# A change to a kernel

A Trainium2 kernel in raw Bass. Each change is traced through the code before it is run; then its result is given, and at the end why.

## The inputs

From the reference program:

~~~python
D_MODEL = 1024
BATCH = 1
SEQ = 512
DEPTH = 1
DEC_BATCH = 8
DEC_SEQ = 8
PAST_LEN = 2048
PAGE_SIZE = 128
HEAD_DIM = 64
D_ATTN = D_MODEL // 2
N_HEADS = D_ATTN // HEAD_DIM
N_KV_HEADS = N_HEADS // 4
GQA_GROUP = N_HEADS // N_KV_HEADS
KV_DIM = N_KV_HEADS * HEAD_DIM
N_BRANCH = 3
CMP_LEN = 32
CMP_STRIDE = 16
CMP_HIDDEN = HEAD_DIM
SEL_BLOCK = 64
N_SEL = 16
WINDOW = 512
ROT_DIM = HEAD_DIM // 4
ROPE_THETA = 500000.0
D_CONV = D_MODEL - D_ATTN
CONV_W = 3
D_MIX = D_ATTN + D_CONV
D_FF = ((8 * D_MODEL + 3 * 256 - 1) // (3 * 256)) * 256
N_IN = D_ATTN + 2 * N_BRANCH * KV_DIM + N_BRANCH * N_HEADS + 3 * D_CONV
Q_BLOCK = 64
EPS = 1e-6
NEG_INF = -1e30
SEL_BONUS = 1e3
kernel_name = 'hymba_nsa_shortconv_adaln_step'
~~~

The reference program's inputs, by name, type and shape:

~~~text
x_prompt: float32 [1, 512, 1024]
x_sample: float32 [8, 8, 1024]
cache_k_cmp: float32 [1, 160, 128, 2, 64]
cache_v_cmp: float32 [1, 160, 128, 2, 64]
cache_k_slc: float32 [1, 160, 128, 2, 64]
cache_v_slc: float32 [1, 160, 128, 2, 64]
state_k_win: float32 [1, 8, 512, 2, 64]
state_v_win: float32 [1, 8, 512, 2, 64]
state_conv: float32 [1, 8, 2, 512]
page_table: int32 [8, 16]
c_prompt: float32 [1, 1024]
c_sample: float32 [8, 1024]
w_ada: float32 [1, 1024, 6144]
b_ada: float32 [1, 6144]
ln1_g: float32 [1, 1024]
w_in: float32 [1, 1024, 2840]
q_norm_g: float32 [1, 64]
k_norm_g: float32 [1, 3, 64]
pe_cmp: float32 [1, 32, 64]
w_ck1: float32 [1, 2048, 64]
w_ck2: float32 [1, 64, 64]
w_cv1: float32 [1, 2048, 64]
w_cv2: float32 [1, 64, 64]
w_conv: float32 [1, 3, 512]
attn_out_g: float32 [1, 512]
conv_out_g: float32 [1, 512]
w_o: float32 [1, 1024, 1024]
ln2_g: float32 [1, 1024]
w_gu: float32 [1, 1024, 5632]
w_down: float32 [1, 2816, 1024]
~~~

## The kernel

This version passes the check below. Parts that the changes do not touch are left out, as marked.

~~~python
from contextlib import ExitStack
import concourse.bass as bass
import numpy as np
from concourse import mybir
ALU = mybir.AluOpType
ACT = mybir.ActivationFunctionType
AX = mybir.AxisListType.X
F32 = mybir.dt.float32
F32R = mybir.dt.float32r
I32 = mybir.dt.int32
U32 = mybir.dt.uint32
D = 1024
SEQ, NB, NQ = 512, 8, 8
TS = NB * NQ
TOK = SEQ + TS
HALF = TOK // 2
HD, NH, NKV, G = 64, 8, 2, 4
# ... lines 18 to 23 left out
NFT = NF // 128
NC1 = 30
NSEL_FREE = 13
LIFT, TIE = 2.0 ** 64, 1e-30
EPS = 1e-6
NEG = -1e30
QS = HD ** -0.5
WR = 4
CR = 4
TM = [128, 128, 128, 128, TS]
WIDE = TOK + TS
DN_ORDER = (4, 0, 1, 2, 3)
DN_KC = ((0, 1, 2, 3, 4, 5), (4, 3, 2, 1, 0, 5))
KEPT = NFT + 6
TQ, TKC, TVC, TKS, TVS, TKW, TVW, TG, TEND = 0, 512, 640, 768, 896, 1024, 1152, 1280, 1304
# ... lines 39 to 45 stand in the diff
HEADS_AT_ONCE = (4, 2, 1, 1)
STEPS = [(t, br, tuple(range(i, i + HEADS_AT_ONCE[t]))) for t in range(4) for br in range(2) for i in range(0, G, HEADS_AT_ONCE[t])]
NST = len(STEPS)
FIRST = [[s for s in range(NST) if STEPS[s][0] == t][0] for t in range(4)] + [NST]
# ... lines 50 to 60 stand in the diff
CONV_SCALE, SAMPLE_OUT, SAMPLE_SQUARE, ADA_ROWS, MOD_TURN, MOD_COLS, GATES, ROOT = 8, 9, 13, 14, 17, 18, 17, 22
def constants():
    c = np.zeros((128, C_END), np.float32)
    p = np.arange(128)
    c[:, C_ID:C_ID + 128] = np.eye(128)
    inv = np.float32(500000.0) ** (-np.arange(8, dtype=np.float32) * np.float32(2.0) / np.float32(16))
    def cs(pos):
        ang = pos.astype(np.float32)[:, None] * inv[None, :]
        return np.concatenate([np.cos(ang), np.sin(ang)], 1)
    for t in range(5):
        c[:, C_ROPE + 16 * t:C_ROPE + 16 * t + 16] = cs(t * 128 + p if t < 4 else PAST + p % NQ)
    c[:, C_ROPEC:C_ROPEC + 16] = cs(p * 16 + 31)
    c[:, C_CAUS + 384:C_CAUS + 512] = np.where(p[None, :] <= p[:, None], 0, NEG)
# ... lines 74 to 80 left out
    for gp in range(4):
# ... lines 82 to 92 left out
def plan_banks():
    start, ring, wide, low_ring, extra = [], [], [], [], []
# ... lines 95 to 111 left out
    for n in range(3):
        for m in range(4):
            ring += [("cv", n, m, h) for h in range(2)]
            if n == 2:
                if m < 2:
                    ring += [("xt", 16 + m, i) for i in range(4)]
                if m in (1, 2):
                    ring.append(("pre", 15 + m))
                if m == 0:
                    ring += [("qT", g) for g in range(4)] + [("kct", 0)]
                if m == 1:
                    ring.append(("cS", 0))
                if m in (2, 3):
                    ring.append(("cmp", 14 + m))
                if m == 2:
                    ring.append(("cPT", 0))
                if m == 3:
                    ring.append(("imp", 0))
    ring += [("kct", 1), ("ulast",), ("kTn",)]
    pairs = len(ring)
    def turned(gp, c):
        return [("T", gp, c, b) for b in range(2)]
    ring += turned(0, 0) + [("yss", 0)] + turned(0, 1) + [("yss", 1)]
    wide += [("cO", 0)]
    for gp in range(4):
        more = gp < 3
        ring += [("S", gp, 0)] + turned(gp, 2) + [("S", gp, 1)]
        ring += [("cS", gp + 1)] * more
        ring += turned(gp, 3) + [("S", gp, 2)] + turned(gp, 4) + [("kct", 2)] * (gp == 0) + [("S", gp, 3)]
        ring += [("cPT", gp + 1)] * more
        ring += [("S", gp, 4), ("Sn", gp)]
# ... lines 143 to 154 stand in the diff
            low_ring += [("pcPT", CMP_TURN[s], hh) for hh in range(2)]
        if s in Q_TURN:
            low_ring.append(("qP", Q_TURN[s]))
        if LAG <= s < NST + LAG:
            low_ring += [("pPT", s - LAG, k) for k in range(2)]
        if s in CMP_SCORE:
            low_ring += [("pcS", CMP_SCORE[s], k) for k in range(2)]
        if s in OUT_SUM:
            low_ring.append(("ss", OUT_SUM[s]))
        if s == MOD_TURN:
            low_ring.append(("mod", 1))
    wide += [("pO", t) for t in range(4)]
    extra += [("ada", 2), ("ada", 1)]
    before = len(ring)
    ring += [("wo", 0, 0), ("wo", 0, 1), ("oT", 4), ("ss", 3)]
    ring += [("wo", 0, t) for t in range(2, 5)]
    for t in range(6):
        if t < 5:
            ring.append(("wo", 1, t))
        if t == 5:
            ring += [("gu", 0, x, 0) for x in range(2)]
        if t:
            ring += [("hT", t - 1, h) for h in range(2)]
    for i, h in GU_ORDER[1:]:
        ring += [("gu", i, x, h) for x in range(2)]
    ring += [("dn", n, t) for n in range(2) for t in DN_ORDER]
    at, used = {}, [0] * 8
    for keys, banks in ((start, (0, 1, 2, 3, 4, 5, 7)), ([("ada", 0)], (6,)), ([("cmp", 15)], (7,)),
                        ([("in", n, t) for n in range(3) for t in range(5)], range(8)),
                        (ring[:pairs], (0, 1, 2, 3, 4, 5)), (ring[pairs:before], (0, 1, 2, 3, 4)),
                        (low_ring, (0, 1, 2, 3, 4)), (extra, (5,)),
                        (ring[before:], (0, 1, 2, 3, 4, 5)), (wide, (6, 7))):
        for i, k in enumerate(keys):
# ... lines 188 to 200 left out
def decoder_kernel(nc, a, o):
    at = plan_banks()
    chunks = plan_weights()
    chunk_of = {k: i for i, (k, _) in enumerate(chunks)}
    with ExitStack() as ctx:
        place = {}
        def sb(name, cols, dt=F32, parts=128):
            place[name] = -(-nc.sbuf_base // 32) * 32
            return ctx.enter_context(nc.sbuf_tensor(name, [parts, cols], dt))
# ... lines 210 to 217 left out
        cst = sb("cst", C_END)
        hbuf = sb("hbuf", 8 * TOK)
        hT = hbuf[:, :].rearrange("p (k n) -> p k n", k=8)
        kTc = hbuf[:, 0:2048].rearrange("p (b s n) -> p b s n", b=2, s=2)
        pT = hbuf[:, 2048:4096].rearrange("p (s n) -> p s n", s=16)
        pTn = hbuf[0:TS, 4096:4352].rearrange("p (x n) -> p x n", x=2)
        ppT = [hbuf[:, c:c + 512].rearrange("p (k n) -> p k n", k=4) for c in (0, 512, 3072, 3584)]
        ppTc = hbuf[0:PNC, 1024:2048].rearrange("p (h n) -> p h n", h=8)
        proj = sb("proj", 5 * TEND)
        pj = proj[:, :].rearrange("p (t n) -> p t n", t=5)
        xs = proj[:, 0:5 * D].rearrange("p (t n) -> p t n", t=5)
        wring = sb("wring", WR * 2048)
        wch = wring[:, :].rearrange("p (r k n) -> p r k n", r=WR, k=4)
        arena = sb("arena", NFT * TOK)
# ... lines 232 to 235 left out
        late = arena[:, CR * 2048:NFT * TOK]
        hcT = late[:, 0:4 * TOK].rearrange("p (f n) -> p f n", f=4)
        ssb, wsb = late[:, 0:2112], late[:, 2112:2688]
        pTw = late[:, 2688:3200].rearrange("p (s n) -> p s n", s=4)
        x1t = late[:, 2688:3712].rearrange("p (s n) -> p s n", s=2)
        osm = late[0:TS, 0:1536].rearrange("p (h c n) -> p h c n", h=8, c=3)
        otmp, sqo = late[:, 1536:2048], late[:, 2048:2560]
        ulr = pj[TS:TS + 18, 4, 0:512]
        uvT = sb("uvT", 4 * TOK)
# ... lines 245 to 249 left out
        crow, scrow = hbuf[0:9, 2 * D:3 * D], hbuf[0:9, D:2 * D]
        ptf = hbuf[0:NB, 0:128]
        sgb = uvT[:, 0:2 * TOK].rearrange("p (s n) -> p s n", s=2)
        yt = uvT[:, 2 * TOK:2 * TOK + 1024].rearrange("p (s n) -> p s n", s=2)
        mem = sb("mem", 4 * TOK + 2048 + 7168)
        vTt = mem[:, 0:4 * TOK]
        vT = vTt.rearrange("p (f n) -> p f n", f=4)
        att = mem[:, 4 * TOK + 2048:]
        w1v = att[:, 0:2048].rearrange("p (x j r h) -> p x j r h", x=2, j=8, r=2)
        gbc = att[:, 5120:7168].rearrange("p (s n) -> p s n", s=2)
        rk1, yrs = att[:, 2048:2948], att[:, 4864:5440]
        kTn = att[:, 3584:3712].rearrange("p (x n) -> p x n", x=2)
        kcT = [att[:, c:c + 128] for c in (4096, 4224, 4352, 4480, 4608, 4736, 3712, 3840, 3968)]
        kcm = att[:, 4864:6016].rearrange("p (b n) -> p b n", b=9)
        vcm = att[:, 6016:7168].rearrange("p (b n) -> p b n", b=9)
        nrm_room = [(att[:, 4096:4608], att[:, 4608:4864]), (uvT[:, 2088:2216], uvT[:, 2216:2280])]
        xcmp = [z.rearrange("p (j k c) -> p j k c", j=8, k=2) for z in
                (uvT[:, 0:2048], vTt[:, 0:2048], uvT[:, 0:512], uvT[:, 512:1024])]
        arows = sb("arows", 1536)
# ... lines 269 to 277 stand in the diff
        cT = sb("cT", 256)
        stT = sb("stT", 64)
        modt = sb("modt", 288)
        mod = modt[:, :].rearrange("p (l x k b) -> p l x k b", l=2, x=2, k=8)
        gains = sb("gains", 256)
        ulast = sb("ulast", 72)
        gat = sb("gat", 120)
        gate = gat[:, :].rearrange("p (t h c) -> p t h c", t=5, h=8)
# ... lines 286 to 292 stand in the diff
        half = slv[:, 0:2 * NC].rearrange("p (k n) -> p k n", k=2)
        slu = slv[:, 256:256 + 2 * NC].rearrange("p (k n) -> p k n", k=2)
        orows = uvT[:, 0:4 * 192]
        orow = orows[:, :].rearrange("p (g c n) -> p g c n", g=4, c=3)
        pti = sb("pti", 16, I32, parts=NB)[:, :]
        idx = sb("idx", 8, U32)
        idh = sb("idh", 16, U32)
        pebt = sb("pebt", 2, parts=64)
        pct = sb("pct", 8 * PNC)
        pcp = pct[:, :].rearrange("p (h n) -> p h n", h=8)
        epst = sb("epst", 1)
        ident = cst[:, C_ID:C_ID + 128]
        ws = pairs_at("ws", mem, 0, 8192)[:, :].rearrange("p (s x n) -> p s x n", s=2, x=2)
        hhi = pairs_at("hhi", hbuf, 0, 8 * TOK)[:, :].rearrange("p (k n) -> p k n", k=8)
        ws1 = [[pairs_at(f"ws1_{i}_{x}", z, c0, 2048)[:, :] for x, (z, c0) in enumerate(places)]
               for i, places in enumerate((((arena, 4096), (arena, 6144)), ((mem, 4 * TOK + 4096), (arena, 0))))]
        h1hi = [z[:, WIDE * k:WIDE * k + WIDE] for n, z in
                [(n, pairs_at(f"h1hi_{i}", z, c0, n * WIDE)) for i, (n, z, c0) in enumerate(
# ... lines 311 to 317 left out
        dn_hi = [pairs_at(f"dn_hi{i}", z, c0, 4 * WIDE)[:, :].rearrange("p (k n) -> p k n", k=4)
                 for i, (z, c0) in enumerate(((hbuf, 0), (cst, C_ROPE)))]
        dn_lo = [[(k0, n, pairs_at(f"dn_lo{i}_{k0}", z, c0, n * SEQ)[:, :].rearrange("p (k n) -> p k n", k=n))
                  for k0, n, z, c0 in places]
                 for i, places in enumerate((((0, 4, hbuf, 4 * WIDE),), ((0, 2, mem, 8192), (2, 2, proj, 5 * D))))]
        first_hi = [pairs_at(f"first_hi{k}", z, c0, WIDE)[:, :].rearrange("p (k n) -> p k n", k=1)
                    for k, (z, c0) in enumerate(((arows, 0), (uvT, 2 * TOK)))] + [dn_hi[0][:, k:k + 1] for k in (2, 3)]
        first_lo = [pairs_at(f"first_lo{k}", z, c0, SEQ)[:, :].rearrange("p (k n) -> p k n", k=1)
                    for k, (z, c0) in enumerate(((arows, WIDE), (selb, 0)))] + [dn_lo[0][0][2][:, k:k + 1] for k in (2, 3)]
        in_tail, dn_tail = selb[0:TS, :], sgb[0:TS, 0, 0:512]
        qP = [z[:, t] for z in [pairs_at(f"qP{i}", tile, c0, 2048)[:, :].rearrange("p (t y g n) -> p t y g n", t=2, y=2, g=4)
                                for i, (tile, c0) in enumerate(((mem, 4 * TOK + 2048), (arena, 0)))] for t in range(2)]
        kP = [pairs_at(f"kP{y}", tile, c0, 1024)[:, :].rearrange("p (x n) -> p x n", x=2)
              for y, (tile, c0) in enumerate(((mem, 4 * TOK + 2048 + 2560), (arena, 4096)))]
        kcP = pairs_at("kcP", sb("kcP_room", 64), 0, 64)[:, :].rearrange("p (y n) -> p y n", y=2)
# ... lines 333 to 347 left out
        (cleared, scrow_ready, x_square, x_root, xn_ready, hT_ready, u_end_ready, y_ready, y_square, y_inv,
# ... lines 349 to 352 left out
         h1_hi, halves_ready, first_high, first_low, ada_read, kp_high, kp_low, qp_high, in_tail_ready, dn_tail_ready) = (sem(n) for n in (
# ... lines 354 to 357 left out
            "h1_hi halves_ready first_high first_low ada_read kp_high kp_low qp_high in_tail_ready dn_tail_ready").split())
        def ps(key):
            return bank[at[key][0]]
        def want_free(eng, key):
            b, n = at[key]
            if n:
                eng.wait_ge(bank_free[b], n)
        def want_filled(eng, key):
            b, n = at[key]
            eng.wait_ge(bank_filled[b], n + 1)
        def want_emptied(eng, key):
            b, n = at[key]
            eng.wait_ge(bank_free[b], n + 1)
        def fills(ins, key):
            ins.then_inc(bank_filled[at[key][0]], 1)
# ... lines 373 to 393 left out
        def high(copy, dst, src):
            return copy(dst, src)
# ... lines 396 to 453 left out
        def probs(s, k, j):
            w = 128 * (STEPS[s][0] + 1)
            return psb[(2 * s + k) % 8][:, w * j:w * j + w]
        def column(s, k, j):
            return 8 * (s % 4) + k * len(STEPS[s][2]) + j
        block = ctx.enter_context(nc.Block())
        @block.sync
        def _(sp):
# ... lines 462 to 464 left out
            def load(i):
# ... lines 466 to 506 left out
                if kind == "wo" and kh == 0:
                    for k in range(NKV):
# ... lines 509 to 584 left out
            for b in range(NB):
                sp.dma_start(late[NQ * b:NQ * b + NQ, 0:1536].rearrange("q (h n) -> q h n", h=8),
# ... lines 587 to 592 left out
            for n in range(2):
                for i, t in enumerate(DN_ORDER):
# ... lines 595 to 600 left out
        def _(pool):
# ... lines 602 to 620 left out
            for i, (name, b, last) in enumerate(caches):
                if i >= CR:
                    want_filled(pool, caches[i - CR][2])
                if i == 2:
                    hidden_load(0)
                    hidden_load(1)
                    for x, w in enumerate(("w_ck2", "w_cv2")):
# ... lines 628 to 667 left out
            for s in range(NST):
                t, br, gs = STEPS[s]
                pool.wait_ge(p_recip, s + 1)
                for k in range(NKV):
                    for j, g in enumerate(gs):
                        c, h, z = column(s, k, j), G * k + g, probs(s, k, j)
                        pool.tensor_scalar(z, z, pinv[:, c:c + 1], gate[:, t, h, 1 + br:2 + br], ALU.mult, ALU.mult).then_inc(p_scaled, 1)
                if s == GATES:
                    want_filled(pool, ("pS", GATES, 0))
# ... lines 677 to 691 left out
        def spread_chunks(copy, u, i, n):
            key = ("xt", u, i)
            for k in range(2):
                ins = copy(xcmp[u % 2 + (0 if u < 16 else 2)][64 * (i % 2):64 * (i % 2) + 64, 4 * (i // 2):4 * (i // 2) + 4, k, 0:n],
# ... lines 696 to 698 left out
        def _(act):
# ... lines 700 to 706 left out
            for name, n in (("ln1_g", 8), ("ln2_g", 8), ("attn_out_g", 4), ("conv_out_g", 4)):
                dst, src = rowb[r0:r0 + n, :], a[name].rearrange("l (k p) -> (l k) p", p=128)
                if name == "attn_out_g":
                    dst = dst.rearrange("g (k d) -> g k d", k=NKV)
                    src = a[name].rearrange("l (k g d) -> (l g) k d", k=NKV, g=G)
# ... lines 712 to 719 left out
            def spread(u):
                for i in (0, 2):
# ... lines 722 to 724 left out
                    spread_chunks(act.copy, u, i, CH if u < 16 else PCH)
            def second_chunks(u):
# ... lines 727 to 730 left out
                act.copy(half[:, :, 0:m], ps(("pre", u))[64:128, 0:2 * n].rearrange("p (k c) -> p k c", k=2)[:, :, 1:n]
# ... lines 732 to 738 left out
            def first_hidden(k):
                act.wait_ge(h1_mod, min(k + 1, 4))
                high(act.copy, h1hi[k][:, 0:TOK], hT[:, k]).then_inc(h1_hi, 1)
            def high_job1(j):
                if j >= 2:
                    job1_read(act, j - 2)
                for key, raw, hi, lo in job1_parts(j):
                    weights(act, key)
                    ins = high(act.copy, hi, raw)
# ... lines 748 to 753 left out
            def sample_tail(n):
# ... lines 755 to 758 left out
                act.copy(in_tail[:, 0:w], ps(("in", n, 4))[TS:2 * TS, 0:w]).then_inc(in_tail_ready, 1)
            spread(0)
            for u in range(16):
                if u < 15:
                    spread(u + 1)
                if 2 <= u <= 6:
# ... lines 765 to 768 left out
                    act.activation(hbuf[0:TM[t], 0:D], xs[0:TM[t], t, :], ACT.Square, accum_out=small[0:TM[t], t:t + 1]
# ... lines 770 to 780 left out
                for t in X_AT.get(u, ()):
                    want_filled(act, ("xT", t, 1))
                    frees(act.copy(hT[:, 4:8, 128 * t:128 * t + TM[t]],
# ... lines 784 to 798 left out
            for n in (0, 2):
# ... lines 800 to 805 left out
                for t in range(4):
# ... lines 807 to 811 left out
                    frees(act.copy(dst, src), ("in", n, t))
# ... lines 813 to 815 left out
            for m in range(4):
                if m == 2:
                    high_job1(8)
                for h in range(2):
                    want_filled(act, ("cv", 0, m, h))
                    frees(act.copy(hcT[:, m, HALF * h:HALF * h + HALF], ps(("cv", 0, m, h))[:, 0:HALF]), ("cv", 0, m, h))
            for j in range(9, 12):
                high_job1(j)
            def turned_blocks(i):
                want_filled(act, ("kct", i))
                nb, m = (4, NC) if i < 2 else (1, PNC)
                for b in range(4 * i, 4 * i + nb):
                    c0 = 128 * (b - 4 * i)
                    ins = act.copy(kcT[b][:, 0:m], ps(("kct", i))[:, c0:c0 + m])
# ... lines 830 to 833 left out
            def cmp_turned(gp):
# ... lines 835 to 837 left out
                frees(act.copy(ctb, ps(("cPT", gp))[0:NC, 0:128]), ("cPT", gp))
            def cmp_rows(gp):
                want_filled(act, ("cO", gp))
                for i in range(4):
                    r = slice(32 * i, 32 * i + 32)
                    ins = act.copy(orow[r, gp, 0, :], ps(("cO", gp))[r, 64 * (i % 2):64 * (i % 2) + 64])
# ... lines 844 to 858 left out
                    act.activation(gat[0:TS, 96:120], pj[0:TS, 4, TG:TEND], ACT.Exp, scale=-1.0).then_inc(gate_exp, 1)
                if m == 2:
                    second_chunks(17)
                    hidden(17)
                    cmp_turned(0)
            def key_part(gp, c):
                want_filled(act, ("T", gp, c, 0))
                if c >= 2:
                    want_filled(act, ("S", gp, c - 2))
                elif gp:
                    want_filled(act, ("S", gp - 1, c + 3))
                frees(act.copy(kTc[:, 0, c % 2, :], ps(("T", gp, c, 0))[:, :]), ("T", gp, c, 0))
# ... lines 871 to 876 stand in the diff
            frees(act.copy(ulr, ps(("ulast",))[0:18, :]), ("ulast",))
            for h in range(2):
                key_part(0, h)
                if h == 0:
                    nrm(2)
                want_filled(act, ("yss", h))
                frees(act.activation(yrs[:, HALF * h:HALF * h + HALF], ps(("yss", h))[:, 0:HALF], ACT.Sqrt,
                                     bias=epst[:, 0:1], scale=1.0 / 512), ("yss", h))
            for gp in range(4):
                more = gp < 3
                key_part(gp, 2)
                if more:
                    cmp_exp(gp + 1)
                key_part(gp, 3)
                key_part(gp, 4)
                if gp == 0:
                    turned_blocks(2)
                    want_emptied(act, ("kct", 2))
# ... lines 895 to 900 stand in the diff
                for i in (0, 2, 4):
                    want_filled(act, ("PT", gp, i))
                    dst = pTw if i == 4 else pT[:, 4 * i:4 * i + 4, :]
                    frees(act.copy(dst, ps(("PT", gp, i))[:, :].rearrange("p (s n) -> p s n", s=4)), ("PT", gp, i))
                if more:
# ... lines 906 to 918 stand in the diff
                act.activation(sqo, ps(("pO", t))[:, :], ACT.Square).then_inc(a_square, 1)
            for s in range(NST + LAG):
                if s < NST:
                    for k in range(NKV):
                        want_emptied(act, ("pS", s, k))
                        for j in range(len(STEPS[s][2])):
                            z, c = probs(s, k, j), column(s, k, j)
                            act.activation(z, z, ACT.Exp, bias=pmin[:, c:c + 1], scale=-1.0, accum_out=psum[:, c:c + 1]).then_inc(p_soft, 1)
                if s in CMP_TURN:
                    t = CMP_TURN[s]
                    for hh in range(2):
                        want_filled(act, ("pcPT", t, hh))
                        frees(act.copy(ppTc[:, 4 * hh:4 * hh + 4, :],
                                       ps(("pcPT", t, hh))[0:PNC, :].rearrange("p (h n) -> p h n", h=4)), ("pcPT", t, hh))
                if s in Q_TURN:
                    queries_high(Q_TURN[s])
                if s in OUT_COPY:
                    t = OUT_COPY[s]
                    want_filled(act, ("ss", t))
                    frees(act.copy(ssr[:, 128 * t:128 * t + 128], ps(("ss", t))[:, 0:128]), ("ss", t))
                if s >= LAG:
                    v = s - LAG
                    n = len(STEPS[v][2]) * (STEPS[v][0] + 1)
                    for k in range(NKV):
                        key = ("pPT", v, k)
                        want_filled(act, key)
                        frees(act.copy(ppT[(2 * v + k) % 4][:, 0:n, :], ps(key)[:, 0:128 * n].rearrange("p (k n) -> p k n", n=128)), key)
                if s in CMP_EXP:
                    cmp_prob(CMP_EXP[s])
# ... lines 948 to 959 left out
            def second_half(t):
# ... lines 961 to 967 left out
                for k0, n, z, _ in hlo_at[1:]:
                    ins = high(act.copy, hhi[:, k0:k0 + n, cols], z[:, :, cols])
                ins.then_inc(h_high, 1)
            def high_job(j):
# ... lines 972 to 974 left out
                for key, (raw, hi, lo) in zip(keys, job_parts(j)):
                    weights(act, key)
                    ins = high(act.copy, hi, raw)
# ... lines 978 to 980 left out
                elif j > NFT and j != KEPT:
# ... lines 982 to 987 left out
                    for raw, hi, lo in job_acts(j):
                        ins = high(act.copy, hi[:, :, 0:TOK], raw)
                    ins.then_inc(hi_ready, 1)
            def first_acts(k0, k1):
                for k in range(k0, k1):
# ... lines 993 to 995 left out
                    high(act.copy, hi[:, :, 0:TOK], raw).then_inc(first_high, 1)
            for t in range(6):
                if t < 5:
# ... lines 999 to 1001 left out
                    act.activation(late[0:TM[t], 0:D], xs[0:TM[t], t, :], ACT.Square, accum_out=small[0:TM[t], 16 + t:17 + t]
# ... lines 1003 to 1025 left out
            def down_tail(n):
# ... lines 1027 to 1029 left out
                act.copy(dn_tail, ps(("dn", n, 4))[TS:2 * TS, :]).then_inc(dn_tail_ready, 1)
# ... lines 1031 to 1037 left out
        def _(dve):
# ... lines 1039 to 1293 left out
            def cmp_select(gp):
                link(dve.tensor_reduce(sel32[:, 1:31], rk1.rearrange("p (j i) -> p j i", j=NC1), AX, ALU.add))
                link(dve.tensor_scalar(sel32[:, 1:31], sel32[:, 1:31], NSEL_FREE - 0.5, NEG, ALU.is_gt, ALU.mult))
                link(dve.tensor_copy(selb[:, 128 * gp:128 * gp + 128].rearrange("p (j c) -> p j c", j=32),
# ... lines 1298 to 1363 left out
            def scores(gp, c):
                key = ("S", gp, c)
                if c < 4:
                    m = selb[:, 128 * gp:128 * gp + 128].unsqueeze(1).to_broadcast([128, 4, 128])
# ... lines 1368 to 1372 left out
            def cmp_shifted(t):
                if t:
                    want_filled(dve, ("pcPT", t - 1, 1))
                mb = cst[:, C_CMB + PNC * t:C_CMB + PNC * (t + 1)].unsqueeze(1).to_broadcast([128, 4, PNC])
                for k in range(NKV):
                    key = ("pcS", t, k)
                    want_filled(dve, key)
                    frees(dve.tensor_tensor(pcp[:, 4 * k:4 * k + 4, :],
                                            ps(key)[:, 0:128].rearrange("p (h n) -> p h n", h=4)[:, :, 0:PNC], mb, ALU.add), key)
                    want_emptied(dve, key)
                link(dve.tensor_reduce(small[:, 160:168], pcp, AX, ALU.max))
                dve.tensor_tensor(pcp, pcp, small[:, 160:168].unsqueeze(2).to_broadcast([128, 8, PNC]), ALU.subtract
                                  ).then_inc(p_in, 1)
            def cmp_normed(t):
                dve.wait_ge(p_exp, t + 1)
                m01 = cst[:, C_CM01 + PNC * t:C_CM01 + PNC * (t + 1)].unsqueeze(1).to_broadcast([128, 8, PNC])
                link(dve.tensor_tensor(pcp, pcp, m01, ALU.mult))
                link(dve.tensor_reduce(small[:, 160:168], pcp, AX, ALU.add))
                link(dve.tensor_scalar(small[:, 160:168], small[:, 160:168], 1e-30, None, ALU.max))
                link(dve.reciprocal(small[:, 160:168], small[:, 160:168]))
                link(dve.tensor_tensor(small[:, 160:168], small[:, 160:168], gate[:, t, :, 0], ALU.mult))
                dve.tensor_tensor(pcp, pcp, small[:, 160:168].unsqueeze(2).to_broadcast([128, 8, PNC]), ALU.mult
                                  ).then_inc(p_prob, 1)
            def keys_low():
                dve.wait_ge(kp_high, 1)
                low(dve, kcP[:, 1, 0:PNC], kcT[8][:, 0:PNC], kcP[:, 0, 0:PNC]).then_inc(kp_low, 1)
                for x in range(2):
                    dve.wait_ge(kp_high, x + 2)
                    frees(low(dve, kP[1][:, x], ps(("kP", x))[:, :], kP[0][:, x]), ("kP", x))
            def queries_low(t):
                dve.wait_ge(qp_high, t + 1)
                frees(low(dve, qP[t][:, 1], ps(("qP", t))[:, :].rearrange("p (g n) -> p g n", g=4), qP[t][:, 0]), ("qP", t))
            def sample_heads(gp, x):
                key = ("O", gp, x)
                want_filled(dve, key)
                for i in range(4):
                    r = slice(32 * i, 32 * i + 32)
                    ins = dve.tensor_scalar(orow[r, gp, 1 + x, :], ps(key)[r, 64 * (i % 2):64 * (i % 2) + 64],
                                            small[r, 116 + x:117 + x], None, ALU.mult)
                frees(ins, key)
                if x:
                    want_emptied(dve, ("cO", gp))
                    want_emptied(dve, ("O", gp, 1))
                    dve.tensor_copy(small[:, 251:252], orow[:, gp, 2, 0:1]).then_inc(o_row, 1)
# ... lines 1417 to 1420 left out
            for gp in range(4):
                more = gp < 3
# ... lines 1423 to 1430 left out
                if more:
                    cmp_scores(gp + 1)
                key_part(gp, 3)
                if gp:
                    sample_heads(gp - 1, 0)
                scores(gp, 2)
                key_part(gp, 4)
                if more:
                    cmp_probs(gp + 1)
                if gp:
                    sample_heads(gp - 1, 1)
                scores(gp, 3)
                scores(gp, 4)
                nm = cst[:, C_NEW + 64 * gp:C_NEW + 64 * gp + 64]
                masked(("Sn", gp), ssb[:, 2048:2112], ps(("Sn", gp))[:, 0:64], nm, 4)
                frees(masked(("Sn", gp), wsb[:, 512:576], ps(("Sn", gp))[:, 64:128], nm, 6), ("Sn", gp))
# ... lines 1447 to 1453 stand in the diff
                    cmp_groups(gp + 1)
                    cmp_importance(gp + 1)
                    cmp_rank(gp + 1)
                for i in (1, 3, 5):
                    key = ("PT", gp, i)
                    if i == 5:
                        evac(key, pTn, ps(key)[0:TS, 0:256].rearrange("p (x n) -> p x n", x=2))
                    else:
                        evac(key, pT[:, 4 * i:4 * i + 4, :], ps(key)[:, :].rearrange("p (s n) -> p s n", s=4))
                    if i == 1 and more:
                        cmp_select(gp + 1)
# ... lines 1465 to 1479 stand in the diff
                dve.reciprocal(pinv[:, c], psum[:, c]).then_inc(p_recip, 1)
            def out_raw(t):
                key = ("pO", t)
                dve.wait_ge(a_square, t + 1)
                frees(dve.tensor_tensor(oT[:, :, 128 * t:128 * t + 128], ps(key)[:, :].rearrange("p (g n) -> p g n", g=G),
                                        colT[:, 16:20].unsqueeze(2).to_broadcast([128, G, 128]), ALU.mult), key)
            def sample_out():
                dve.wait_ge(rows_back, 128)
                ov = pj[0:TS, 4, 0:512].rearrange("p (h d) -> p h d", h=8)
                ot = otmp[0:TS, :].rearrange("p (h d) -> p h d", h=8)
                for x in range(3):
                    cf = gate[0:TS, 4, :, x:x + 1].to_broadcast([TS, 8, 64])
# ... lines 1492 to 1495 left out
                        dve.tensor_tensor(ov, ov, ot, ALU.add).then_inc(attn_ready, 1)
            for s in range(NST + 1):
                if s < NST:
                    t, _, gs = STEPS[s]
                    w = 128 * (t + 1)
                    for k in range(NKV):
                        key = ("pS", s, k)
                        want_filled(dve, key)
                        if s >= 4:
                            want_filled(dve, ("pPT", s - 4, k))
                        for j in range(len(gs)):
                            c = column(s, k, j)
# ... lines 1508 to 1515 stand in the diff
                    cmp_shifted(CMP_EXP[s])
                if s in CMP_NORM:
                    cmp_normed(CMP_NORM[s])
                if s == CONV_SCALE:
                    scale_conv()
                if s == SAMPLE_OUT:
                    sample_out()
                if s == ADA_ROWS:
                    ada_rows(1)
                if s == MOD_COLS:
                    mod_cols(1)
                if s in OUT_SUM:
# ... lines 1528 to 1531 left out
            dve.tensor_scalar(otmp[0:TS, :].rearrange("p (g k d) -> p g k d", g=G, k=NKV),
                              pj[0:TS, 4, 0:512].rearrange("p (k g d) -> p g k d", g=G, k=NKV), small[0:TS, 20:21], None, ALU.mult
# ... lines 1534 to 1555 left out
            def first_half(t):
# ... lines 1557 to 1563 left out
                link(high(dve.tensor_copy, hhi[:, 0:4, cols], z[:, :, cols]))
# ... lines 1565 to 1599 left out
            for h in range(2):
# ... lines 1601 to 1603 left out
                for k0, n, z, zl in dst:
# ... lines 1605 to 1615 left out
                    link(high(dve.tensor_copy, hhi[:, k0:k0 + n, SEQ:TOK], w))
# ... lines 1617 to 1655 left out
        def _(pe):
# ... lines 1657 to 1659 left out
            def products(dst, pairs, first, last):
                for k, ((sh, sl), (mh, ml)) in enumerate(pairs):
# ... lines 1662 to 1665 left out
            def products_tail(dst, pairs, first, last):
                for k, (s, (mh, ml)) in enumerate(pairs):
# ... lines 1668 to 1897 left out
            for x, c in enumerate((TKS, TKW)):
# ... lines 1899 to 1933 left out
                    want_free(pe, key)
                    pe.wait_ge(s_exp, 2 * gp + (1 if i < 4 else 2))
                    if i < 5:
                        src = wsb[:, 0:512] if i == 4 else ssb[:, 512 * i:512 * i + 512]
                        for s in range(4):
                            ins = turn(ps(key)[:, 128 * s:128 * s + 128], src[:, 128 * s:128 * s + 128])
                    else:
                        turn(ps(key)[0:TS, 0:128], ssb[:, 2048:2112])
                        ins = turn(ps(key)[0:TS, 128:256], wsb[:, 512:576])
                    fills(ins, key)
            def values(gp):
                for i in range(6):
# ... lines 1946 to 1952 stand in the diff
                        pe.wait_ge(win_loaded[1], 32 * (gp + 1))
                    if x:
                        vv = [wnd[:, 1, b, :].rearrange("p (s n) -> p s n", s=4) for b in range(2)]
                        pp, ns, vc = pTw, 4, TVW
                    else:
                        vv = [cache(pe, 18 + 4 * gp + b) for b in range(2)]
                        pp, ns, vc = pT, 16, TVS
                    for s in range(ns):
                        for b in range(2):
                            r = slice(64 * b, 64 * b + 64)
                            pe.matmul(ps(key)[r, 0:128], pp[:, s, r], vv[b][:, s, :], start=s == 0, stop=False)
                    for b in range(2):
# ... lines 1965 to 1969 left out
            def turn_prompt_keys():
                for x, c in enumerate((TKS, TKW)):
                    key = ("kP", x)
                    want_free(pe, key)
                    for t in range(4):
                        ins = turn(ps(key)[:, 128 * t:128 * t + 128], pj[:, t, c:c + 128])
                    fills(ins, key)
            def turn_prompt_queries(t):
                key = ("qP", t)
                want_free(pe, key)
                for g in range(G):
                    ins = turn(ps(key)[:, 128 * g:128 * g + 128], pj[:, t, 128 * g:128 * g + 128])
                fills(ins, key)
            def side_by_side(dst, t, g, keys):
                for y, (a_, b_) in enumerate(((0, 1), (1, 0), (0, 0))):
                    for k in range(NKV):
                        r = slice(64 * k, 64 * k + 64)
                        ins[k] = pe.matmul(dst[k], qP[t][r, a_, g, :], keys[b_][r], start=y == 0, stop=y == 2)
            ins = [None, None]
            def prompt_cmp_products(t):
                pe.wait_ge(kp_low, 1)
                want_emptied(pe, ("qP", t))
                for k in range(NKV):
                    want_free(pe, ("pcS", t, k))
                for g in range(G):
                    side_by_side([ps(("pcS", t, k))[:, 32 * g:32 * g + 32] for k in range(NKV)], t, g,
# ... lines 1996 to 2001 stand in the diff
                key = ("yss", h)
                want_free(pe, key)
                for m in range(4):
                    last = pe.matmul(ps(key)[:, 0:HALF], cst[:, C_ONE:C_ONE + 128], hcT[:, m, HALF * h:HALF * h + HALF],
                                     start=m == 0, stop=m == 3)
                fills(last, key)
            want_emptied(pe, ("kct", 1))
            want_emptied(pe, ("kTn",))
            for gp in range(4):
                more = gp < 3
                score(gp, 0)
                turn_keys(gp, 2)
                score(gp, 1)
                if more:
                    cmp_scores(gp + 1)
                turn_keys(gp, 3)
                score(gp, 2)
                turn_keys(gp, 4)
                if gp == 0:
                    turn_blocks(2)
                score(gp, 3)
                if more:
# ... lines 2024 to 2040 stand in the diff
                want_free(pe, key)
                pe.wait_ge(a_square, t + 1)
                for g in range(G):
# ... lines 2044 to 2062 stand in the diff
                    for hh in range(2):
                        key = ("pcPT", t, hh)
                        want_free(pe, key)
                        for j in range(4):
                            last = turn(ps(key)[0:PNC, 128 * j:128 * j + 128], pcp[:, 4 * hh + j, :])
                        fills(last, key)
                if s in CMP_VALUE:
                    t = CMP_VALUE[s]
                    key = ("pO", t)
                    want_free(pe, key)
                    for hh in range(2):
                        want_emptied(pe, ("pcPT", t, hh))
                    for g in range(G):
                        for k in range(NKV):
                            pe.matmul(ps(key)[64 * k:64 * k + 64, 128 * g:128 * g + 128], vcm[0:PNC, 8, 64 * k:64 * k + 64],
                                      ppTc[:, G * k + g, :], start=g == 0, stop=False)
                if s in Q_TURN:
                    turn_prompt_queries(Q_TURN[s])
                if LAG <= s < NST + LAG:
                    v = s - LAG
                    t, _, gs = STEPS[v]
                    for k in range(NKV):
                        key = ("pPT", v, k)
                        want_free(pe, key)
                        for j in range(len(gs)):
                            pe.wait_ge(p_scaled, SOFT[v] + len(gs) * k + j + 1)
# ... lines 2089 to 2092 left out
                if s > LAG:
                    v = s - LAG - 1
                    t, br, gs = STEPS[v]
                    for k in range(NKV):
                        want_emptied(pe, ("pPT", v, k))
                    for j, g in enumerate(gs):
                        for kk in range(t + 1):
                            for k in range(NKV):
                                c0 = (TVS, TVW)[br] + 64 * k
# ... lines 2102 to 2106 left out
                if s in CMP_SCORE:
                    prompt_cmp_products(CMP_SCORE[s])
                if s in OUT_SUM:
                    sum_squares(OUT_SUM[s])
                if s in ADA1_AT:
                    ada_step(1, ADA1_AT[s])
# ... lines 2113 to 2177 left out
            def down(n, t, j, ks, first, last):
# ... lines 2179 to 2181 left out
                if t == 4:
                    return products_tail(dst, [(acts[k][0][:, SEQ:WIDE], w[i]) for i, k in enumerate(ks)], first, last)
                return products(dst, [((acts[k][0][:, cols], acts[k][1][:, cols]), w[i]) for i, k in enumerate(ks)], first, last)
# ... lines 2185 to 2217 left out
_OUTS += [(f"p_{n}", (1, 1, SEQ, NKV, HD)) for n in ("k_cmp", "v_cmp", "k_slc", "v_slc", "k_win", "v_win")]
_OUTS += [("p_conv", (1, 1, 2, 512))]
_OUTS += [(f"s_{n}", (1, NB, NQ, NKV, HD)) for n in ("k_cmp", "v_cmp", "k_slc", "v_slc")]
_OUTS += [(f"s_{n}", (1, NB, SEQ, NKV, HD)) for n in ("k_win", "v_win")]
# ... lines 2222 to 2228 left out
    arrays, ins, outs = {}, {}, {}
# ... lines 2230 to 2233 left out
        ins[name] = nc.dram_tensor(f"in_{name}", x.shape, _mybir.dt.from_np(x.dtype), kind="ExternalInput").ap()
# ... lines 2235 to 2239 left out
~~~

## The check

Each version is built for the chip and then run in the instruction-level simulator with its race detector on. The run must end, and the outputs must be finite and agree with the reference within bounds. A version can fail by a data race, a semaphore race, a deadlock, NaN or inf, wrong values, a read of memory that it has not written, or a refusal by the build. The simulator fills memory that was never written with NaN and refuses most reads of bytes that still belong to an earlier tile.

## Change 1, to the kernel above

~~~diff
--- before.py
+++ after.py
@@ -39,7 +39,7 @@
 C_ID, C_P8, C_ROPE, C_ROPEC, C_CAUS, C_CMB, C_CM01, C_NEW, C_WIN, C_OVL, C_TRI, C_ONE, C_END = np.cumsum(
     [0, 128, 8, 80, 16, 512, 124, 124, 256, 512, 32, 900, 128]).tolist()
 ADA_AT = {4: 0, 5: 1, 6: 2, 7: 3, 8: 4, 9: 5, 10: 6, 11: 7}
-ADA1_AT = {1: 0, 3: 1, 5: 2, 6: 3, 8: 4, 9: 5, 11: 6, 13: 7}
+ADA1_AT = {2: 0, 3: 1, 5: 2, 6: 3, 8: 4, 9: 5, 11: 6, 13: 7}
 X_AT = {8: (0, 1), 9: (2, 3), 10: (4,)}
 GU_ORDER = [(0, 0), (1, 0), (0, 1), (1, 1)] + [(i, h) for i in range(2, NFT) for h in range(2)]
 ADA_COLS = [(0, 2048), (3 * D, 2048), (2 * D, 1024), (5 * D, 1024)]
@@ -50,11 +50,11 @@
 SOFT = [sum(NKV * len(x[2]) for x in STEPS[:s]) for s in range(NST + 1)]
 LAG = 3
 Q_TURN = {0: 1, 2: 2, 8: 3}
-CMP_SCORE = {1: 1, 4: 2, 10: 3}
-CMP_EXP = {2: 1, 5: 2, 11: 3}
-CMP_NORM = {3: 1, 6: 2, 12: 3}
-CMP_TURN = {1: 0, 4: 1, 7: 2, 14: 3}
-CMP_VALUE = {3: 0, 5: 1, 9: 2, 16: 3}
+CMP_SCORE = {2: 1, 4: 2, 10: 3}
+CMP_EXP = {3: 1, 5: 2, 11: 3}
+CMP_NORM = {4: 1, 6: 2, 12: 3}
+CMP_TURN = {2: 0, 5: 1, 7: 2, 14: 3}
+CMP_VALUE = {3: 0, 6: 1, 9: 2, 16: 3}
 OUT_SQUARE = {6: 0, 10: 1, 18: 2}
 OUT_SUM = {7: 0, 11: 1, 19: 2}
 OUT_COPY = {8: 0, 12: 1, 20: 2}
@@ -143,12 +143,15 @@
         if more:
             ring.append(("imp", gp + 1))
             wide.append(("cO", gp + 1))
+        else:
+            ring += [("kP", x) for x in range(2)] + [("qP", 0)] + [("pcS", 0, k) for k in range(2)]
         ring += [("PT", gp, i) for i in range(6)]
+        if not more:
+            ring += [("pS", 0, k) for k in range(2)] + [("qP", 1)] + [("pS", 1, k) for k in range(2)]
         if more:
             ring += turned(gp + 1, 0) + turned(gp + 1, 1)
         wide += [("O", gp, 0), ("O", gp, 1)]
-    low_ring += [("kP", x) for x in range(2)] + [("qP", 0)] + [("pcS", 0, k) for k in range(2)]
-    for s in range(NST + LAG + 1):
+    for s in range(2, NST + LAG + 1):
         if s < NST:
             low_ring += [("pS", s, k) for k in range(2)]
         if s in CMP_TURN:
@@ -269,9 +272,10 @@
         stc = arows[0:16, 512:1024]
         rowb = sb("rowb", 128, parts=52)
         winb = mem[:, 4 * TOK:4 * TOK + 2048]
+        selb = sb("selb", 512)
         wnd = winb.rearrange("p (x b n) -> p x b n", x=2, b=2)
-        psb = [late[:, 2688:3200], late[:, 3200:3712], hbuf[:, 2048:2560], hbuf[:, 2560:3072], hbuf[:, 4096:4608]]
-        psb += [winb[:, 512 * i:512 * i + 512] for i in range(3)]
+        psb = [winb[:, 0:512], winb[:, 512:1024], late[:, 3200:3712], selb[:, :], hbuf[:, 2048:2560], hbuf[:, 2560:3072],
+               hbuf[:, 4096:4608], winb[:, 1024:1536]]
         ssr = late[:, 3712:4224]
         w2 = sb("w2", 128, parts=64)
         colT = sb("colT", 52)
@@ -286,7 +290,6 @@
         small = sb("small", 256)
         psum, pinv, pmin = small[:, 128:160], small[:, 176:208], small[:, 208:240]
         hss, hrt = sb("hss", NORM_COL[-1]), sb("hrt", NORM_COL[-1])
-        selb = sb("selb", 512)
         sel32 = sb("sel32", 32)
         imps = sb("imps", NC1)
         slv = late[0:64, 2304:2816]
@@ -871,6 +874,13 @@
             def cmp_prob(t):
                 act.wait_ge(p_in, t + 1)
                 act.activation(pct[:, :], pct[:, :], ACT.Exp, scale=QS).then_inc(p_exp, 1)
+            def queries_high(t):
+                want_filled(act, ("qP", t))
+                high(act.copy, qP[t][:, 0], ps(("qP", t))[:, :].rearrange("p (g n) -> p g n", g=4)).then_inc(qp_high, 1)
+            def prompt_keys_high():
+                for x in range(2):
+                    want_filled(act, ("kP", x))
+                    high(act.copy, kP[0][:, x], ps(("kP", x))[:, :]).then_inc(kp_high, 1)
             cmp_rows(0)
             turned_blocks(1)
             want_filled(act, ("ulast",))
@@ -895,6 +905,9 @@
                     high(act.copy, kcP[:, 0, 0:PNC], kcT[8][:, 0:PNC]).then_inc(kp_high, 1)
                 if more:
                     cmp_turned(gp + 1)
+                else:
+                    prompt_keys_high()
+                    queries_high(0)
                 act.wait_ge(s_min, gp + 1)
                 act.activation(ssb, ssb, ACT.Exp, bias=small[:, 112:113], scale=-1.0, accum_out=small[:, 114:115]).then_inc(s_exp, 1)
                 act.activation(wsb, wsb, ACT.Exp, bias=small[:, 113:114], scale=-1.0, accum_out=small[:, 115:116]).then_inc(s_exp, 1)
@@ -906,13 +919,6 @@
                     key_part(gp + 1, 0)
                     key_part(gp + 1, 1)
                     cmp_rows(gp + 1)
-            def queries_high(t):
-                want_filled(act, ("qP", t))
-                high(act.copy, qP[t][:, 0], ps(("qP", t))[:, :].rearrange("p (g n) -> p g n", g=4)).then_inc(qp_high, 1)
-            for x in range(2):
-                want_filled(act, ("kP", x))
-                high(act.copy, kP[0][:, x], ps(("kP", x))[:, :]).then_inc(kp_high, 1)
-            queries_high(0)
             cmp_prob(0)
             def out_square(t):
                 want_filled(act, ("pO", t))
@@ -1447,7 +1453,10 @@
                 want_emptied(dve, ("Sn", gp))
                 dve.tensor_reduce(small[:, 112:113], small[:, 104:109], AX, ALU.min)
                 dve.tensor_reduce(small[:, 113:114], small[:, 109:111], AX, ALU.min).then_inc(s_min, 1)
-                if gp == 3:
+                if not more:
+                    keys_low()
+                    queries_low(0)
+                    cmp_shifted(0)
                     dve.wait_ge(bias_loaded, 64)
                     ada_rows(2)
                 if more:
@@ -1465,15 +1474,8 @@
                 if more:
                     key_part(gp + 1, 0)
                     key_part(gp + 1, 1)
-                else:
-                    keys_low()
-                    queries_low(0)
-                    cmp_shifted(0)
                 dve.wait_ge(s_exp, 2 * gp + 2)
                 link(dve.reciprocal(small[:, 116:118], small[:, 114:116]))
-            for x in range(2):
-                sample_heads(3, x)
-            cmp_normed(0)
             def inverse_sums(s):
                 dve.wait_ge(p_soft, SOFT[s + 1])
                 c = slice(column(s, 0, 0), column(s, 0, 0) + NKV * len(STEPS[s][2]))
@@ -1508,8 +1510,13 @@
                             ins = dve.tensor_tensor_reduce(probs(s, k, j), ps(key)[:, w * j:w * j + w], cst[:, C_CAUS + 512 - w:C_CAUS + 512],
                                                            -QS, 3e38, ALU.add, ALU.min, pmin[:, c:c + 1])
                         frees(ins, key)
+                if s == 0:
+                    cmp_normed(0)
                 if s:
                     inverse_sums(s - 1)
+                if s == 1:
+                    for x in range(2):
+                        sample_heads(3, x)
                 if s in Q_TURN:
                     queries_low(Q_TURN[s])
                 if s in CMP_EXP:
@@ -1946,7 +1953,7 @@
                     want_emptied(pe, ("PT", gp, i))
                 for x in range(2):
                     if gp == 3 and x:
-                        prompt_cmp_products(0)
+                        prompt_scores(1)
                     key = ("O", gp, x)
                     want_free(pe, key)
                     if x:
@@ -1996,6 +2003,18 @@
                                  [kcP[:, y, :] for y in range(2)])
                 for k in range(NKV):
                     fills(ins[k], ("pcS", t, k))
+            def prompt_scores(s):
+                t, br, gs = STEPS[s]
+                w = 128 * (t + 1)
+                if t == 0:
+                    want_emptied(pe, ("kP", br))
+                for k in range(NKV):
+                    want_free(pe, ("pS", s, k))
+                for j, g in enumerate(gs):
+                    side_by_side([ps(("pS", s, k))[:, w * j:w * j + w] for k in range(NKV)], t, g,
+                                 [kP[y][:, br, 0:w] for y in range(2)])
+                for k in range(NKV):
+                    fills(ins[k], ("pS", s, k))
             for h in range(2):
                 turn_keys(0, h)
                 pe.wait_ge(y_square, 4)
@@ -2024,17 +2043,22 @@
                     cmp_turn(gp + 1)
                 score(gp, 4)
                 score_new(gp)
+                if not more:
+                    turn_prompt_keys()
+                    turn_prompt_queries(0)
                 ada_step(2, 2 * gp)
                 if more:
                     cmp_values(gp + 1)
                 ada_step(2, 2 * gp + 1)
+                if not more:
+                    prompt_cmp_products(0)
                 turn_probs(gp)
                 if more:
                     turn_keys(gp + 1, 0)
                     turn_keys(gp + 1, 1)
                 else:
-                    turn_prompt_keys()
-                    turn_prompt_queries(0)
+                    prompt_scores(0)
+                    turn_prompt_queries(1)
                 values(gp)
             def sum_squares(t):
                 key = ("ss", t)
@@ -2044,19 +2068,9 @@
                     last = pe.matmul(ps(key)[:, 0:128], cst[:, C_ONE:C_ONE + 128], sqo[:, 128 * g:128 * g + 128],
                                      start=g == 0, stop=g == G - 1)
                 fills(last, key)
-            for s in range(NST + LAG + 1):
-                if s < NST:
-                    t, br, gs = STEPS[s]
-                    w = 128 * (t + 1)
-                    if t == 0:
-                        want_emptied(pe, ("kP", br))
-                    for k in range(NKV):
-                        want_free(pe, ("pS", s, k))
-                    for j, g in enumerate(gs):
-                        side_by_side([ps(("pS", s, k))[:, w * j:w * j + w] for k in range(NKV)], t, g,
-                                     [kP[y][:, br, 0:w] for y in range(2)])
-                    for k in range(NKV):
-                        fills(ins[k], ("pS", s, k))
+            for s in range(2, NST + LAG + 1):
+                if 2 <= s < NST:
+                    prompt_scores(s)
                 if s in CMP_TURN:
                     t = CMP_TURN[s]
                     pe.wait_ge(p_prob, t + 1)
~~~

### Trace

1. The diff, in order.
- ADA1_AT first key 1→2.
- CMP_SCORE, CMP_EXP, CMP_NORM, CMP_TURN and CMP_VALUE move tile 0/1 entries later. Q_TURN stays `{0: 1, 2: 2, 8: 3}`.
- plan_banks puts kP, qP0, pcS0 before PT of gp 3, and pS0, qP1, pS1 after it. low_ring starts at s=2.
- selb is allocated earlier and psb gets new rooms.
- ACT: prompt_keys_high and queries_high(0) move into gp 3.
- DVE: keys_low, queries_low(0), cmp_shifted(0) move before the PT copies; cmp_normed(0) goes to s=0 and sample_heads(3,x) to s=1.
- PE: prompt_scores is factored out. Steps 0 and 1 run inside gp 3 and values(3), qP1 is turned before values(3), and the loop starts at 2.

2. Step table. HEADS_AT_ONCE (4,2,1,1) gives t=0: s=0,1; t=1: s=2..5; t=2: s=6..13; t=3: s=14..21. NST=22. ADA1_AT 2 lies inside the PE loop, and no printed table keeps a key the loop misses except Q_TURN[0], which PE now serves by hand with `turn_prompt_queries(1)`. ACT and DVE still reach it at s=0.

3. Banks. ring[pairs:before] holds 6 + 26 + 25 + 25 + 28 = 110 keys over five banks. In gp 3 the indices are T(3,4) 89,90; S3 91; S4 92; Sn 93; kP 94,95; qP0 96; pcS0 97,98; PT 99..104; pS0 105,106; qP1 107; pS1 108,109. Taking round robin as printed by `enumerate(keys)`, pS0 takes banks 0,1, qP1 bank 2, pS1 banks 3,4, and low_ring restarts at bank 0: pS2 gets banks 0,1 after pS0. The assignment lines themselves are left out.

4. Does PE issue in that order? It runs score_new, turn_prompt_keys, turn_prompt_queries(0), prompt_cmp_products(0), turn_probs, prompt_scores(0), turn_prompt_queries(1), then values(3) with prompt_scores(1) inside. This is the ring order.

5. Could gp 3 hang? kP waits on T(3,4), freed by key_part(3,4). DVE keys_low waits kp_high, raised by ACT before its s_min wait. DVE has already raised s_min. pcS0 needs kp_low and qP0 emptied; DVE gives both before cmp_shifted(0) waits for pcS0. PT waits s_exp, which follows on ACT. No cycle appears. At s=1 DVE waits pS1, issued by PE before O(3,1); sample_heads(3,·) then waits for O, which PE issues without needing s=1. pO(0), at PE s=3, waits for O to be freed, which happens at DVE s=1.

6. New psb rooms. s=0 writes winb[0:1024], the window keys; their last reader turn_keys(3,4) precedes pS0 on PE, and matmuls complete in order. s=1 writes late[3200:3712], outside pTw's 2688:3200, and selb, last read by DVE scores(3,·) before. s=2 writes hbuf 2048:3072 inside pT; the DVE waits for pS2 filled, issued after values(3). s=3 writes pTn and window values, also after values(3). These close by the same filled waits.

7. kP[0] at att 2560:3584 overlaps rk1 (2048:2948), last read in cmp_select(3) during gp 2 on DVE. kP's turning follows S(3,2), whose keys need DVE key_part in gp 3. That orders it. kP[1] sits in arena at 4096; the cache slot mapping is left out, so its relation to values(3) cannot be decided here.

8. qP[1]: who orders its readers? The writers are ACT, `high(act.copy, qP[t][:, 0], ...)` incrementing qp_high, and DVE, `frees(low(dve, qP[t][:, 1], ...), ("qP", t))`. The only PE wait that names that completion is in prompt_cmp_products: `want_emptied(pe, ("qP", t))`. prompt_scores has `if t == 0: want_emptied(pe, ("kP", br))` and `want_free(pe, ("pS", s, k))`, none for qP.

9. Old order: CMP_SCORE had `1: 1`, so at s=1 PE waited for qP1 emptied, and s=2, the first t=1 scores, came afterwards. New order: CMP_SCORE has `2: 1`. In the loop body `prompt_scores(s)` is first and `if s in CMP_SCORE` comes near the end. So at s=2 PE runs prompt_scores(2), with t=1, reading `qP[t][r, a_, g, :]` for a_=0 and 1, before the wait.

10. Does another wait imply it? want_free(pS,2,k) needs pS(0,k) emptied, on banks 0 and 1. DVE frees those in its s=0 score loop, then does cmp_normed(0), waiting on p_exp, and only then `if s in Q_TURN: queries_low(1)`. The free therefore precedes the low write by the whole of cmp_normed's linked chain. ACT's queries_high(1) also comes after its s=0 exponentials. Through another edge: pS1 waits for PT4 and PT5 to be freed, earlier still. O(3,0) and O(3,1) wait for O(2,·), freed in gp 3. values(3) waits for PT emptied and win_loaded; the few hidden lines in values stand in the part for both groups, and nothing printed there concerns qP. PE turning qP1 gives only the PSUM side. Nothing printed orders the write of qP[1] before the read.

11. Would timing hide it? PE finishes values(3) while DVE still handles s=0; in any case the race detector goes by ordering. The region in att held w1v earlier, so stale finite bytes are likely, and the race comes before any value test.

12. Other tiles: t=2 scores start at s=6, and CMP_SCORE 4 waits for qP2 before; t=3 starts at 14, with the wait at 10. t=0: prompt_cmp_products(0) precedes prompt_scores(0). Only t=1 loses its wait.

13. CMP tables for tile 1: score at PE s=2, shift at DVE s=3 after `want_filled(dve, ("pcPT", 0, 1))`, exp on ACT at 3, norm at 4, turn at 5, value at 6. pcPT 0 fills at PE s=2, after p_prob from DVE s=0. No cycle.

14. Weighing: bank order, psb rooms and tile 1's compressed chain close. The score matmuls of s=2 read qP[1] unordered against ACT's and DVE's writes, on every schedule by the printed waits. The forecast is a data race on qP[1], met before any comparison of outputs.

Verdict before the run: it fails with a data race (chance of passing: 5 in 100).

### Result

The version failed with a data race.

~~~text
RaceCondition: Single-core race (core 0)
READ(qP0_70) without proper synchronization with prior op WRITE(qP0_70) which is Activation instruction #276, but this READ is only synchronized with Activation instructions through #266.
Prior Instruction I-1278 : ACT TensorCopy wait:S[bank_filled2]>=48 out=[dt.float32r@qP0_70_set+1024:[[2048, 128], [1, 512]]] in=[dt.float32@bank2_set:[[512, 128], [1, 512]]]  update:S[qp_high]++1
Current Instruction I-6643 :  PE Matmult wait:S[bank_free1]>=48 out=[dt.float32@bank0_set:[[512, 128], [1, 256]]] in=[dt.float32r@kP1_73_set:[[1024, 64], [1, 256]], dt.float32r@qP0_70_set+1024:[[2048, 64], [1, 128]]] start_tensor_calc=True stop_tensor_calc=False tile_size=(64, 128) tile_position=(0, 0) 
~~~

## Trying a fix

Steps 8 to 10 found this: I-6643, PE's s=2 score matmul, reads qP0_70+1024, which is qP[1], against ACT's I-1278. prompt_scores needs its own qP wait. Separately, pcS 2 precedes pcPT 1 yet is freed after it, likely both on bank 0; score it at 5.

~~~diff
--- before.py
+++ after.py
@@ -51,5 +51,5 @@
 LAG = 3
 Q_TURN = {0: 1, 2: 2, 8: 3}
-CMP_SCORE = {2: 1, 4: 2, 10: 3}
+CMP_SCORE = {2: 1, 5: 2, 10: 3}
 CMP_EXP = {3: 1, 5: 2, 11: 3}
 CMP_NORM = {4: 1, 6: 2, 12: 3}
@@ -2007,4 +2007,5 @@
                 t, br, gs = STEPS[s]
                 w = 128 * (t + 1)
+                want_emptied(pe, ("qP", t))
                 if t == 0:
                     want_emptied(pe, ("kP", br))
~~~

queries_low(t) waits for qp_high and then frees qP, so PE's new wait covers both writers; DVE needs nothing from PE's s=2 to reach it. With round robin, pcS 2 moves behind pcPT 1 to banks 1 and 2, and later keys keep their banks. At s=5 ACT empties pcPT 1 before it waits for p_in, so no cycle remains. The main risk is a room overlap at later steps or behind left-out lines. Chance of passing: 85 in 100.

The patched version passed the check.

The run passes both hunks together and shows neither alone, so the deadlock over banks was never seen. The patched version was not run on a chip. The wait cures the race; where the same tile's query was already awaited it adds nothing. Tile 2's compressed score gives up one step of lead. Its bank numbers rest on left-out assignment lines. Returning tile 1's turn to step 4 would also put it first.

## Why change 1 failed

The rule comes from the skill's overview, "Trainium Architecture — The Big Picture": engines run independently and only semaphores order them. Before the change, `prompt_cmp_products(1)` at s=1 waited for the query's release, and every t=1 score came later in PE's order. A chip could multiply stale or half-written queries. The low half was exposed too, since DVE writes it later still.

The second fault, read from the code and not shown by a run, has its own rule. A key whose release waits for another key's filling must not stand before that key on the same bank. `cmp_shifted(2)` frees `("pcS", 2, 0)` only after `want_filled(dve, ("pcPT", t - 1, 1))`. In the failing version PE's `want_free` for `("pcPT", 1, 1)` needs that release first. Before the change, tile 1's turn and tile 2's score shared step 4, with the turn first.

The trace in hindsight. The verdict before the run was right. Steps 8 to 10 decided it: the missing wait, the move from s=1 to s=2, and the bank release that comes before the query writes. Steps 13 and 14 go wrong where they find no cycle and let tile 1's compressed chain close. Counted round robin from `("pS", 2, 0)` as 0, `low_ring` has `("pcS", 2, 0)` at 15 and `("pcPT", 1, 1)` at 20, both on bank 0. PE and DVE would then wait for each other at s=5. That is a deadlock behind the race by the printed code and the round robin. The race was reported first, and the patched version moves tile 2's score behind tile 1's turn.

Step 3 rested on left-out assignment lines, which the message's banks bear out as far as it names them. Step 7 left the arena slot of `kP[1]` open; the patched version leaves that placement alone and passes, which settles it for the check. Step 11's timing remark, that PE finishes `values(3)` while DVE is at s=0, is a guess that no run tested. The trace named no second fault.

To carry over. When a schedule table moves a call that also carries a wait, list the later readers that relied on that wait, and compare their place in the loop body with the call's new step. A bank-free wait proves only what the releasing engine did, or had waited for, before that release. When a table changes the order of keys in a ring, compare each key's place with the fillings that its own release waits for.
